# A change to a kernel

A Trainium2 kernel in Tile. Each change is traced through the code before it is run; then its result is given, and at the end why.

## The inputs

From the reference program:

~~~python
D_MODEL = 1024
BATCH = 1
SEQ = 2048
DEPTH = 1
GRID_W = 64
CTX_LEN = 256
EPS = 1e-6
MLA_HEADS = 4
MLA_Q_LORA = 256
MLA_KV_LORA = 128
MLA_NOPE = 128
MLA_ROPE = 64
MLA_V = 128
MLA_WIDTH = MLA_HEADS * MLA_V
ROPE_BASE = 10000.0
ATTN_BLOCK = 128
HG_HEADS = 4
HG_K = 128
HG_V = 64
HG_WIDTH = HG_HEADS * HG_V
HG_CHUNK = 64
FN_GROUPS = 4
FN_GROUP_DIM = 64
FN_WIDTH = FN_GROUPS * FN_GROUP_DIM
MIX_WIDTH = MLA_WIDTH + HG_WIDTH + FN_WIDTH
FFN_HIDDEN = -(-8 * D_MODEL // (3 * 256)) * 256
O_CQ = 0
O_CKV = O_CQ + MLA_Q_LORA
O_KR = O_CKV + MLA_KV_LORA
O_HQ = O_KR + MLA_ROPE
O_HFF = O_HQ + HG_HEADS * HG_K
O_HFB = O_HFF + HG_HEADS * HG_K
O_HI = O_HFB + HG_HEADS * HG_K
O_HG = O_HI + HG_WIDTH
O_FN = O_HG + HG_WIDTH
IN_WIDTH = O_FN + FN_WIDTH
kernel_name = 'hybrid_mla_hgrn2_fnet_dit'
_drawn_inputs = setup_inputs
def setup_inputs(seed: int = 0) -> dict:
    key = jax.random.key(seed)
    ks = jax.random.split(key, 20)
    f32 = jnp.float32
    def nrm(k, shape, scale):
        return jax.random.normal(k, shape, f32) * scale
    def gain(k, shape):
        return 1.0 + 0.02 * jax.random.normal(k, shape, f32)
    return {
        'x': nrm(ks[0], (BATCH, SEQ, D_MODEL), 1.0),
        'c': nrm(ks[1], (BATCH, D_MODEL), 1.0),
        'ctx': nrm(ks[2], (BATCH, CTX_LEN, D_MODEL), 1.0),
        'c_ctx': nrm(ks[3], (D_MODEL,), 1.0),
        'w_mod': nrm(ks[4], (DEPTH, D_MODEL, 6 * D_MODEL), D_MODEL ** -0.5),
        'b_mod': nrm(ks[5], (DEPTH, 6 * D_MODEL), 0.02),
        'norm1_g': gain(ks[6], (DEPTH, D_MODEL)),
        'norm2_g': gain(ks[7], (DEPTH, D_MODEL)),
        'w_in': nrm(ks[8], (DEPTH, D_MODEL, IN_WIDTH), D_MODEL ** -0.5),
        'q_norm_g': gain(ks[9], (DEPTH, MLA_Q_LORA)),
        'w_uq': nrm(ks[10], (DEPTH, MLA_Q_LORA, MLA_HEADS * (MLA_NOPE + MLA_ROPE)), MLA_Q_LORA ** -0.5),
        'kv_norm_g': gain(ks[11], (DEPTH, MLA_KV_LORA)),
        'w_ukv': nrm(ks[12], (DEPTH, MLA_KV_LORA, MLA_HEADS * (MLA_NOPE + MLA_V)), MLA_KV_LORA ** -0.5),
        'lb_param': nrm(ks[13], (DEPTH, 2, HG_HEADS * HG_K), 1.0),
        'hg_norm_g': gain(ks[14], (DEPTH, HG_WIDTH)),
        'w_fourier': nrm(ks[15], (DEPTH, FN_WIDTH, FN_WIDTH), FN_WIDTH ** -0.5),
        'w_out': nrm(ks[16], (DEPTH, MIX_WIDTH, D_MODEL), MIX_WIDTH ** -0.5),
        'w_gate_up': nrm(ks[17], (DEPTH, D_MODEL, 2 * FFN_HIDDEN), D_MODEL ** -0.5),
        'w_down': nrm(ks[18], (DEPTH, FFN_HIDDEN, D_MODEL), FFN_HIDDEN ** -0.5),
        'final_norm_g': gain(ks[19], (D_MODEL,)),
    }
def setup_inputs(seed=0):
    import zlib
    import numpy as np
    out = dict(_drawn_inputs(seed))
    spreads = {}
    factors = {'ctx': 8.0,
     'norm1_g': 7.032,
     'norm2_g': 13.646,
     'q_norm_g': 24.172,
     'kv_norm_g': 27.106,
     'hg_norm_g': 21.642,
     'final_norm_g': 22.835}
    for name, (base, spread) in spreads.items():
        noise = np.random.default_rng([zlib.crc32(name.encode()), seed]).standard_normal(out[name].shape)
        drawn = base * np.exp(spread * noise) if base else spread * noise
        out[name] = __import__('jax').numpy.asarray(drawn.astype(out[name].dtype))
    for name, factor in factors.items():
        out[name] = (out[name] * factor).astype(out[name].dtype)
    return out
~~~

## The kernel

This version passes the check below. Parts that the changes do not touch are left out, as marked.

~~~python
import math
from contextlib import ExitStack
import numpy as np
import concourse.bass as bass
import concourse.tile as tile
from concourse import mybir
from concourse._compat import with_exitstack
F32 = mybir.dt.float32
F32R = mybir.dt.float32r
U8 = mybir.dt.uint8
AF = mybir.ActivationFunctionType
ALU = mybir.AluOpType
AX = mybir.AxisListType
PSUM = bass.MemoryType.PSUM
DRAM = bass.MemoryType.DRAM
P = 128
D = 1024
KT = D // P
SEQ = 2048
CTX = 256
NTOK = SEQ + CTX
TB = 512
NB = SEQ // TB
EPS = 1e-6
HID = 2816
HT = HID // P
NKEY = NTOK // P
C_CKV, C_KR, C_HQ, C_HFF, C_HFB, C_HI, C_HG, C_FN = 256, 384, 448, 960, 1472, 1984, 2240, 2496
V_C, V_CC, V_N1, V_N2, V_BM, V_LB, V_QG, V_ROWS = 0, 8, 16, 24, 32, 80, 88, 90
def strided(t, offset, dims):
    a = t[:]
    return bass.AP(tensor=a.tensor, offset=a.offset + offset, ap=[list(a.ap[0])] + [list(d) for d in dims])
# ... lines 33 to 38 left out
):
    nc = tc.nc
    pe, act, dve, pool, sp = nc.tensor, nc.scalar, nc.vector, nc.gpsimd, nc.sync
    dram = ctx.enter_context(tc.tile_pool(name="dram", bufs=1, space=DRAM))
    const = ctx.enter_context(tc.tile_pool(name="const", bufs=1))
    mlap = [dram.tile([CTX if b == NB else TB, 512], F32, name=f"mlap{b}") for b in range(NB + 1)]
    wts = dram.tile([P, 4096], F32, name="wts")
    dsbs = [dram.tile([4, P, 4, 64], F32, name=f"dsbs{b}") for b in range(NB + 1)]
    uva = dram.tile([NB - 1, TB, 512], F32, name="uva")
    uvz = dram.tile([TB, 512], F32, name="uvz")
    gates = [dram.tile([TB, 256], F32, name=f"gates{b}") for b in range(NB)]
    qbs = [dram.tile([4, P, TB], F32, name=f"qbs{b}") for b in range(NB)]
    os_ = [dram.tile([TB, 256], F32, name=f"os{b}") for b in range(NB)]
    mixt = [dram.tile([D, TB], F32, name=f"mixt{b}") for b in range(NB)]
    def hi(eng, dst, src):
        if eng is pool:
            pool.tensor_scalar(dst, src, 1.0, 0.0, ALU.mult, ALU.add)
        elif eng is act:
            act.copy(dst, src)
        else:
            dve.tensor_copy(dst, src)
    def lo(dst, src, h, eng=None):
        (eng or dve).tensor_tensor(dst, src, h, ALU.subtract)
    def mm3(ps, ah, al, bh, bl, first, last):
        pe.matmul(ps, ah, bl, start=first, stop=False)
        pe.matmul(ps, ah, bh, start=False, stop=False)
        pe.matmul(ps, al, bh, start=False, stop=last)
    ident = const.tile([P, P], F32, name="ident")
    sp.dma_start(ident, k_ident)
    half = const.tile([P, 16], F32, name="half")
    dve.memset(half, -0.5)
    vecs = const.tile([P, V_ROWS], F32, name="vecs")
    modt = const.tile([P, 2, 16], F32, name="modt")
    mod2t = const.tile([P, 16], F32, name="mod2t")
    gain1 = const.tile([P, 2, 8], F32, name="gain1")
    gain2 = const.tile([P, 8], F32, name="gain2")
    lbt = const.tile([P, 8], F32, name="lbt")
    omlb = const.tile([P, 8], F32, name="omlb")
    csil = const.tile([P, 16], F32, name="csil")
    qg = const.tile([P, 2], F32, name="qg")
    fbs = const.tile([P, 4, NKEY], F32, name="fbs")
    ones = const.tile([P, P], F32, name="ones")
    dve.memset(ones, 1.0)
    def rstd(rp, ssq, n, scale, name):
        m = rp.tile([P, 16], F32, tag="rs_m", name=name + "m")
        r = rp.tile([P, 16], F32, tag="rs_r", name=name + "r")
        pool.tensor_scalar(m[:, :n], ssq, scale, EPS, ALU.mult, ALU.add)
        pool.tensor_tensor(r[:, :n], m[:, :n], half[:, :n], ALU.pow)
        return r
    with ExitStack() as ph:
        pad = ph.enter_context(tc.tile_pool(name="p0pad", bufs=1))
        pad.tile([P, 112 * 256], F32, name="pad0")
        pl = ph.enter_context(tc.tile_pool(name="p0", bufs=1, reuse_waits="tile"))
        wpl = ph.enter_context(tc.tile_pool(name="p0w", bufs=3, reuse_waits="tile"))
        ps0 = ph.enter_context(tc.tile_pool(name="p0ps", bufs=1, reuse_waits="tile", space=PSUM))
        rows = pl.tile([V_ROWS, P], F32, name="rows")
# ... lines 95 to 104 left out
        pst = ps0.tile([P, V_ROWS], F32, name="pst")
# ... lines 106 to 109 left out
        le = pl.tile([P, 8], F32, name="le")
        ls = pl.tile([P, 8], F32, name="ls")
# ... lines 112 to 117 left out
        pm = [ps0.tile([2, 512], F32, name=f"pm{n}") for n in range(4)]
        cv = csil.rearrange("p (w k) -> p k w", w=2)
        for kt in range(KT):
            wt = wpl.tile([P, 2048], F32, name="wt")
# ... lines 122 to 124 left out
        mrow = pl.tile([2, 2048], F32, name="mrow")
        for n in range(4):
            (act.copy if n % 2 else dve.tensor_copy)(mrow[:, n * 512:(n + 1) * 512], pm[n])
        pmt = ps0.tile([P, 16, 2], F32, name="pmt")
        for f in range(16):
# ... lines 130 to 133 left out
    with ExitStack() as ph:
        b4 = ph.enter_context(tc.tile_pool(name="p1b4", bufs=4, reuse_waits="tile"))
        e2 = ph.enter_context(tc.tile_pool(name="p1e2", bufs=2, reuse_waits="tile"))
        ea = ph.enter_context(tc.tile_pool(name="p1ea", bufs=1, reuse_waits="tile"))
        wp = ph.enter_context(tc.tile_pool(name="p1w", bufs=2, reuse_waits="tile"))
        xmp = ph.enter_context(tc.tile_pool(name="p1xm", bufs=9, reuse_waits="tile"))
        odd = ph.enter_context(tc.tile_pool(name="p1odd", bufs=1, reuse_waits="tile"))
        cp = ph.enter_context(tc.tile_pool(name="p1c", bufs=1, reuse_waits="tile"))
        b1 = ph.enter_context(tc.tile_pool(name="p1b1", bufs=1, reuse_waits="tile"))
        b2 = ph.enter_context(tc.tile_pool(name="p1b2", bufs=2, reuse_waits="tile"))
        e1 = ph.enter_context(tc.tile_pool(name="p1e1", bufs=1, reuse_waits="tile"))
        eb = ph.enter_context(tc.tile_pool(name="p1eb", bufs=1, reuse_waits="tile"))
        hp = [ph.enter_context(tc.tile_pool(name="p1even", bufs=1, reuse_waits="tile")), odd]
        pss = ph.enter_context(tc.tile_pool(name="p1pss", bufs=2, reuse_waits="tile", space=PSUM))
        psm = ph.enter_context(tc.tile_pool(name="p1psm", bufs=4, reuse_waits="tile", space=PSUM))
        ps1 = ph.enter_context(tc.tile_pool(name="p1ps1", bufs=1, reuse_waits="tile", space=PSUM))
        masks = cp.tile([P, 5, TB], U8, name="masks")
        maskf = b1.tile([P, 5, P], F32, tag="kt", name="maskf")
# ... lines 152 to 154 left out
        kvg = eb.tile([P, 128], F32, name="kvg")
        sp.dma_start(kvg, kv_norm_g[0:1, :].to_broadcast([P, 128]))
        cwh = e1.tile([P, 2, 512], F32R, name="cwh")
        cwl = e1.tile([P, 2, 512], F32R, name="cwl")
        bd = e1.tile([P, 2, P], F32, tag="zh", name="bd")
        sp.dma_start(bd, k_dft64.rearrange("s p q -> p s q"))
        wf = e1.tile([P, 2, 256], F32, tag="zl", name="wf")
        sp.dma_start(wf, w_fourier[0].rearrange("(k p) n -> p k n", p=P))
        for k in range(2):
            pcw = psm.tile([P, 512], F32, tag="mm", name="pcw")
# ... lines 165 to 169 left out
        for h in range(4):
            state[h] = b2.tile([P, 64], F32, tag=f"S{h}", bufs=6, name=f"S{h}_i")
            dve.memset(state[h], 0.0)
        blocks = [(ctx_in[0], 1, 0, CTX, NB)] + [(x[0], 0, b * TB, TB, b) for b in range(NB)]
        def load_w(cols, n, k0, nk, eng):
            raw = wp.tile([P, 1536], F32, tag="wraw", bufs=3, name="wraw")
            wh = wp.tile([P, 1536], F32R, tag="wh", name="wh")
            wl = wp.tile([P, 1536], F32R, tag="wl", name="wl")
            rv = raw[:, :nk * n].rearrange("p (k n) -> p k n", k=nk)
            o = 0
            for s, wd in cols:
                sp.dma_start(rv[:, :, o:o + wd],
                             w_in[0, k0 * P:(k0 + nk) * P, s:s + wd].rearrange("(k p) n -> p k n", p=P))
                o += wd
            hi(eng, wh[:, :nk * n], raw[:, :nk * n])
            lo(wl[:, :nk * n], raw[:, :nk * n], wh[:, :nk * n])
            return (wh[:, :nk * n].rearrange("p (k n) -> p k n", k=nk),
                    wl[:, :nk * n].rearrange("p (k n) -> p k n", k=nk))
        def pieces(n):
            step = min(4, 1536 // n)
            return [(k0, min(step, KT - k0)) for k0 in range(0, KT, step)]
        def prep(blk):
            src, w, t0, T, bi = blk
            nt = T // P
            xs = []
            ssq = e2.tile([P, 4], F32, tag="ssq", name="ssq")
            for t in range(nt):
                xt = b4.tile([P, D], F32, tag="xt", name="xt")
                sp.dma_start(xt, src[t0 + t * P:t0 + (t + 1) * P, :])
                junk = ea.tile([P, D], mybir.dt.bfloat16, tag="junk", name="junk")
                act.activation(junk, xt, AF.Square, accum_out=ssq[:, t:t + 1])
                xs.append(xt)
            r = rstd(e2, ssq[:, :nt], nt, 1.0 / D, "rx")
            for t in range(nt):
                dve.tensor_scalar(xs[t], xs[t], r[:, t:t + 1], None, ALU.mult)
            xh, xl = [], []
            for k in range(KT):
                pt = ps1.tile([P, TB], F32, tag="tp", name="ptx")
                for t in range(nt):
                    pe.transpose(pt[:, t * P:(t + 1) * P], xs[t][:, k * P:(k + 1) * P], ident)
                xm = e2.tile([P, TB], F32, tag="xmt", name="xmt")
                act.activation(xm[:, :T], pt[:, :T], AF.Identity, bias=modt[:, w, k:k + 1], scale=gain1[:, w, k:k + 1])
                h = xmp.tile([P, TB], F32R, tag="xh", name="xh")
                l = xmp.tile([P, TB], F32R, tag="xl", name="xl")
                hi(pool, h[:, :T], xm[:, :T])
                lo(l[:, :T], xm[:, :T], h[:, :T])
                xh.append(h)
                xl.append(l)
            return xh, xl
        def token_major(xm, blk, cols):
            T = blk[3]
            n = sum(wd for _, wd in cols)
            acc = [psm.tile([P, 512], F32, tag="mm", name="acc") for _ in range(T // P)]
            for k0, nk in pieces(n):
                wh, wl = load_w(cols, n, k0, nk, pool if T == TB else act)
                for k in range(nk):
                    kk = k0 + k
                    for t in range(T // P):
                        ts = slice(t * P, (t + 1) * P)
                        mm3(acc[t][:, :n], xm[0][kk][:, ts], xm[1][kk][:, ts], wh[:, k, :], wl[:, k, :],
                            kk == 0, kk == KT - 1)
            return acc
        def feature_major(xm, blk, cols):
            T = blk[3]
            n = sum(wd for _, wd in cols)
            acc = [psm.tile([P, TB], F32, tag="mm", name="accf") for _ in range(n // P)]
            for k0, nk in pieces(n):
                wh, wl = load_w(cols, n, k0, nk, pool if T == TB else act)
                for k in range(nk):
                    kk = k0 + k
                    for f in range(n // P):
                        fs = slice(f * P, (f + 1) * P)
                        mm3(acc[f][:, :T], wh[:, k, fs], wl[:, k, fs], xm[0][kk][:, :T], xm[1][kk][:, :T],
                            kk == 0, kk == KT - 1)
            return acc
        def hgrn(blk, h, acc, vt):
            lat = blk[1] == 0
            T = blk[3]
            nch = T // P
            bi = blk[4]
            ch0 = 4 * bi
            hs = slice(h * 64, (h + 1) * 64)
            if lat:
                pq, pff, pfb = acc
            else:
                pff, pfb = acc
            f3 = hp[h % 2].tile([P, 3, T], F32, tag="f3", name="f3")
            act.activation(f3[:, 0, :], pff[:, :T], AF.Sigmoid)
            act.activation(f3[:, 1, :], pfb[:, :T], AF.Sigmoid)
            for d in range(2):
                i = d * 4 + h
                pool.tensor_scalar(f3[:, d, :], f3[:, d, :], omlb[:, i:i + 1], lbt[:, i:i + 1], ALU.mult, ALU.add)
            k2 = hp[h % 2].tile([P, 2, T], F32, tag="k2", name="k2")
            pool.tensor_scalar(k2, f3[:, 0:2, :], -1.0, 1.0, ALU.mult, ALU.add)
            if lat:
                pool.tensor_scalar(f3[:, 2, :], f3[:, 0, :], 1.0, 0.0, ALU.mult, ALU.add)
                q = hp[h % 2].tile([P, T], F32, tag="q", name="q")
                act.activation(q, pq[:, :T], AF.Sigmoid)
                dve.tensor_tensor(q, pq[:, :T], q, ALU.mult)
                q2 = hp[h % 2].tile([P, 2, T], F32, tag="q2", name="q2")
                dve.tensor_tensor(q2, f3[:, 1:3, :], strided(q, 0, [[0, 2], [1, T]]), ALU.mult)
                kd = b1.tile([P, T], F32, tag="kd", name="kd")
                dve.tensor_tensor(kd, k2[:, 0, :], k2[:, 1, :], ALU.add)
                pr = b1.tile([P, TB], F32, tag="pr", name="pr")
            tt = f3
            ns = 3 if lat else 2
            m = 1
            while m < P:
                npair = T // (2 * m)
                nb = T // m
                if lat and m <= 16:
                    ku = b2.tile([P, T], F32, tag="ku", name="ku")
                    act.copy(strided(ku, 0, [[2 * m, npair], [m, 2], [1, m]]),
                             strided(k2, 0, [[2 * m, npair], [T + m, 2], [1, m]]))
                    psl = pss.tile([P, TB], F32, tag="hs", name="psl")
                    for cc in range(nch):
# ... lines 286 to 288 left out
                    if m == 1:
                        act.copy(pr, psl)
                    else:
                        dve.copy_predicated(pr, masks[:, {2: 0, 4: 1, 8: 2, 16: 3}[m], :], psl)
                elif lat:
                    if m == 32:
                        pf = pss.tile([P, TB], F32, tag="hs", name="pfin")
# ... lines 296 to 298 left out
                    for cc in range(nch):
                        for pp in range(64 // m):
                            a = pp * 2 * m
                            g = cc * P + a
                            pe.matmul(pf[a:a + m, g + m:g + 2 * m], k2[:, 0, g:g + m], q2[:, 1, g + m:g + 2 * m],
                                      start=True, stop=True, tile_position=(0, a))
                            pe.matmul(pf[a + m:a + 2 * m, g:g + m], k2[:, 1, g + m:g + 2 * m], q2[:, 0, g:g + m],
                                      start=True, stop=True, tile_position=(0, a + m))
                kv = strided(k2, 0, [[2 * m, npair], [T + m, 2], [1, m]])
                dve.tensor_tensor(kv, kv, strided(tt, 1, [[2, npair], [nb - 1, 2], [0, m]]), ALU.mult)
                if lat:
                    qv = strided(q2, 0, [[2 * m, npair], [T + m, 2], [1, m]])
                    dve.tensor_tensor(qv, qv, strided(tt, nb + 1, [[2, npair], [nb - 1, 2], [0, m]]), ALU.mult)
                nt_ = b1.tile([P, 3, npair], F32, tag=f"tt{m}", name=f"tt{m}")
# ... lines 313 to 317 left out
            kt = b1.tile([P, 2, 4, P], F32, tag="kt", name="kt")
            for d in range(2):
                pk = ps1.tile([P, TB], F32, tag="tp", name="pk")
                for cc in range(nch):
                    pe.transpose(pk[:, cc * P:(cc + 1) * P], k2[:, d, cc * P:(cc + 1) * P], ident)
                (act.copy if d else dve.tensor_copy)(kt[:, d, :nch, :], pk[:, :T].rearrange("p (c k) -> p c k", k=P))
            pd = ps1.tile([P, 2, 4, 64], F32, tag="ho", name="pd")
            for d in range(2):
                for cc in range(nch):
                    pe.matmul(pd[:, d, cc, :], kt[:, d, cc, :], vt[:, cc, hs], start=True, stop=True)
            dsb = b2.tile([P, 4, 64], F32, tag="dsb", name="dsb")
            act.copy(dsb[:, :nch, :], pd[:, 1, :nch, :])
            act.dma_start(dsbs[bi][h, :, :nch, :], dsb[:, :nch, :])
            sts = []
            for cc in range(nch):
                sts.append(state[h])
                sn = b2.tile([P, 64], F32, tag=f"S{h}", bufs=6, name=f"S{h}")
                dve.scalar_tensor_tensor(sn, state[h], tt[:, 0, cc:cc + 1], pd[:, 0, cc, :], ALU.mult, ALU.add)
                state[h] = sn
            if lat:
                dve.copy_predicated(pr, masks[:, 4, :], pf)
                act.dma_start(qbs[bi][h], q2[:, 0, :])
                po = ps1.tile([P, 2, 4, 64], F32, tag="ho", name="po")
                for cc in range(nch):
                    cs = slice(cc * P, (cc + 1) * P)
                    pe.matmul(po[:, 0, cc, :], pr[:, cs], vt[:, cc, hs], start=True, stop=False)
                    pe.matmul(po[:, 0, cc, :], q2[:, 1, cs], sts[cc], start=False, stop=True)
                ot = b2.tile([P, 4, 64], F32, tag="ot", name="ot")
                act.copy(ot, po[:, 0, :, :])
                act.dma_start(os_[bi][:, hs].rearrange("(c p) n -> p c n", p=P), ot)
        def fourier_in(xm, blk):
            acc = feature_major(xm, blk, [(C_FN, 256)])
            zh = e1.tile([P, 2, TB], F32R, tag="zh", name="zh")
            zl = e1.tile([P, 2, TB], F32R, tag="zl", name="zl")
            for f in range(2):
                hi(act, zh[:, f, :], acc[f])
                lo(zl[:, f, :], acc[f], zh[:, f, :])
            for t in range(4):
                ts = slice(t * P, (t + 1) * P)
                pu = psm.tile([P, 512], F32, tag="mm", name="pu")
                for f in range(2):
                    mm3(pu, zh[:, f, ts], zl[:, f, ts], cwh[:, f, :], cwl[:, f, :], f == 0, f == 1)
                uv = e1.tile([P, 512], F32, tag="uv", bufs=2, name="uv")
                act.copy(uv, pu)
                sp.dma_start((uva[blk[4]] if blk[4] < NB - 1 else uvz)[t * P:(t + 1) * P, :], uv)
        def attention_in(xm, blk):
            _, w, t0, T, bi = blk
            lat = w == 0
            nt = T // P
            c0 = 0 if lat else C_CKV
            acc = token_major(xm, blk, [(c0, 448 - c0)])
            pt = ea.tile([P, 4, 448], F32, tag="pt", name="pt")
            sq = e2.tile([P, 2, 4], F32, tag="sq", name="sq")
            for t in range(nt):
                act.copy(pt[:, t, c0:448], acc[t][:, :448 - c0])
                junk = ea.tile([P, D], mybir.dt.bfloat16, tag="junk", name="junk2")
                if lat:
                    act.activation(junk[:, :256], pt[:, t, 0:256], AF.Square, accum_out=sq[:, 0, t:t + 1])
                act.activation(junk[:, 256:384], pt[:, t, 256:384], AF.Square, accum_out=sq[:, 1, t:t + 1])
            rq = rstd(e2, sq[:, 0, :], 4, 1.0 / 256, "rq") if lat else None
            rk = rstd(e2, sq[:, 1, :nt], nt, 1.0 / 128, "rk")
            for t in range(nt):
                if lat:
                    dve.tensor_scalar(pt[:, t, 0:256], pt[:, t, 0:256], rq[:, t:t + 1], None, ALU.mult)
                dve.scalar_tensor_tensor(pt[:, t, 256:384], pt[:, t, 256:384], rk[:, t:t + 1], kvg, ALU.mult, ALU.mult)
            if lat:
                rope = ea.tile([P, 2, 4, 64], F32, tag="rope", name="rope")
                for s in range(2):
                    sp.dma_start(rope[:, s], k_rope[s, t0:t0 + TB, :].rearrange("(c p) n -> p c n", p=P))
                ra = eb.tile([P, 4, 64], F32, tag="ra", name="ra")
                rb = eb.tile([P, 4, 64], F32, tag="rb", name="rb")
                kr = pt[:, :, 384:448]
                dve.tensor_tensor(ra, kr, rope[:, 0], ALU.mult)
                krv = kr.rearrange("p c (a s n) -> p c a s n", a=2, s=2)
                rbv = rb.rearrange("p c (a s n) -> p c a s n", a=2, s=2)
                snv = rope[:, 1].rearrange("p c (a s n) -> p c a s n", a=2, s=2)
                for s in range(2):
                    dve.tensor_tensor(rbv[:, :, :, s, :], krv[:, :, :, 1 - s, :], snv[:, :, :, s, :], ALU.mult)
                dve.tensor_tensor(kr, ra, rb, ALU.add)
            sp.dma_start(mlap[bi][:, c0:448].rearrange("(c p) n -> p c n", p=P), pt[:, :nt, c0:448])
            sp.dma_start(mlap[bi][:, 448:512].rearrange("(c p) n -> p c n", p=P), pt[:, :nt, 384:448])
        def attention_weights():
            dve.tensor_scalar(qg, vecs[:, V_QG:V_QG + 2], 1.0 / math.sqrt(192.0), None, ALU.mult)
            uq = ea.tile([P, 2, 4, 192], F32, tag="pt", name="uq")
            sp.dma_start(uq, w_uq[0].rearrange("(k p) (h n) -> p k h n", p=P, h=4))
            ukv = e1.tile([P, 4, 2, P], F32, tag="zh", name="ukv")
            sp.dma_start(ukv, w_ukv[0].rearrange("p (h s n) -> p h s n", h=4, s=2))
            def parts(src, shape, o):
                h = e1.tile([P, 512], F32R, tag="uv", bufs=2, name="wph")
                hv = h.rearrange("p (a h n) -> p a h n", a=shape[0], h=shape[1])
                hi(act, hv, src)
                sp.dma_start(wts[:, o:o + 512], h.bitcast(F32))
                l = e1.tile([P, 512], F32R, tag="uv", bufs=2, name="wpl")
                lv = l.rearrange("p (a h n) -> p a h n", a=shape[0], h=shape[1])
                for a in range(shape[0]):
                    lo(lv[:, a], src[:, a], hv[:, a])
                sp.dma_start(wts[:, o + 512:o + 1024], l.bitcast(F32))
            parts(uq[:, :, :, 128:192], (2, 4), 2048)
            parts(strided(ukv, P, [[0, 1], [2 * P, 4], [1, P]]), (1, 4), 3072)
            wabv = wts[:].rearrange("p (x n) -> p x n", n=P)
            for h in range(4):
                pt = pss.tile([P, 512], F32, tag="hs", name="ptw")
                pe.transpose(pt[:, 0:P], ukv[:, h, 0, :], ident)
                for k in range(2):
                    pe.transpose(pt[:, P * (k + 1):P * (k + 2)], uq[:, k, h, 0:128], ident)
                wt = ea.tile([P, 3, P], F32, tag="rope", name="wtt")
                dve.tensor_copy(wt, pt[:, 0:384].rearrange("p (a b) -> p a b", a=3))
                pw = pss.tile([P, 512], F32, tag="hs", name="ptw2")
                for k in range(2):
                    pe.matmul(pw[:, k * P:(k + 1) * P], wt[:, k + 1, :], wt[:, 0, :], start=True, stop=True)
                pwv = pw[:, 0:256].rearrange("p (k n) -> p k n", k=2)
                wh = eb.tile([P, 2, P], F32R, tag="ra", name="wah")
                wl = eb.tile([P, 2, P], F32R, tag="rb", name="wal")
                hi(act, wh, pwv)
                lo(wl, pwv, wh)
                for k in range(2):
                    sp.dma_start(wabv[:, k * 4 + h, :], wh[:, k, :].bitcast(F32))
                    sp.dma_start(wabv[:, 8 + k * 4 + h, :], wl[:, k, :].bitcast(F32))
        xm = prep(blocks[0])
        for n, blk in enumerate(blocks):
            _, w, t0, T, bi = blk
            lat = w == 0
            nt = T // P
            acc = token_major(xm, blk, [(C_HI, 512 if lat else 256)])
            vt = hp[(n + 1) % 2].tile([P, 4, 256], F32, tag="vt", name="vt")
            for t in range(nt):
                dve.tensor_copy(vt[:, t, :], acc[t][:, 0:256])
                if lat:
                    gt = hp[0].tile([P, 256], F32, tag="gt", bufs=2, name="gt")
# ... lines 447 to 449 left out
            end = n + 1 == len(blocks)
            if end:
                attention_in(xm, blk)
            for h in range(4):
                if h == 2 and n == 0:
                    attention_weights()
                if h == 3 and not end:
                    nxm = prep(blocks[n + 1])
                cols = [(C_HFF + h * P, P), (C_HFB + h * P, P)]
                if lat:
                    cols = [(C_HQ + h * P, P)] + cols
                accf = feature_major(xm, blk, cols)
                hgrn(blk, h, accf, vt)
            if not end:
                attention_in(xm, blk)
            if lat:
                fourier_in(xm, blk)
            if n + 1 < len(blocks):
                xm = nxm
    gpool = ctx.enter_context(tc.tile_pool(name="gpool", bufs=1, side="right", reuse_waits="tile"))
    g1b = gpool.tile([P, D], F32, name="g1b")
    g2b = gpool.tile([P, D], F32, name="g2b")
    tail = ctx.enter_context(ExitStack())
    tailps = ctx.enter_context(ExitStack())
    with ExitStack() as ph:
        vp = tail.enter_context(tc.tile_pool(name="p3v", bufs=1, side="right", reuse_waits="tile"))
        qp1 = ph.enter_context(tc.tile_pool(name="p3q1", bufs=1, reuse_waits="tile"))
        qp2 = ph.enter_context(tc.tile_pool(name="p3q2", bufs=2, reuse_waits="tile"))
        cp = ph.enter_context(tc.tile_pool(name="p3c", bufs=1, reuse_waits="tile"))
        psp = tailps.enter_context(tc.tile_pool(name="p3psp", bufs=2, reuse_waits="tile", space=PSUM))
        pso = tailps.enter_context(tc.tile_pool(name="p3pso", bufs=1, reuse_waits="tile", space=PSUM))
        wvh = vp.tile([P, 4, P], F32R, name="wvh")
        wvl = vp.tile([P, 4, P], F32R, name="wvl")
        ckh = vp.tile([P, NKEY, P], F32R, name="ckh")
        ckl = vp.tile([P, NKEY, P], F32R, name="ckl")
        wpeh = cp.tile([P, 2, 256], F32R, name="wpeh")
        wpel = cp.tile([P, 2, 256], F32R, name="wpel")
        wabh = cp.tile([P, 2, 4, P], F32R, name="wabh")
        wabl = cp.tile([P, 2, 4, P], F32R, name="wabl")
        kth = cp.tile([P, NTOK], F32R, name="kth")
        ktl = cp.tile([P, NTOK], F32R, name="ktl")
        kp = cp.tile([P, NTOK], F32R, name="kp")
        def keys(g):
            kv = qp2.tile([P, 2, 256], F32, tag=f"q{g // 2 % 4}", name="kv")
# ... lines 494 to 496 left out
            pt = ps1.tile([P, 512], F32, tag=f"p{'ab'[g // 2 % 2]}{g // 4 % 2}", name="ptk")
# ... lines 498 to 505 left out
        def queries(b):
            t0 = b * TB
            qp = qp1.tile([P, 4, 4, 2, 64], F32, tag="qp", name="qp")
            cq = qp1.tile([P, 4, 256], F32, tag="cq", name="cq")
            sp.dma_start(cq, mlap[b][:, 0:256].rearrange("(c p) n -> p c n", p=P))
            rope = qp1.tile([P, 2, 4, 64], F32, tag="rope", name="rope3")
            for s in range(2):
                sp.dma_start(rope[:, s], k_rope[s, t0:t0 + TB, :].rearrange("(c p) n -> p c n", p=P))
            ch = qp1.tile([P, 2, TB], F32R, tag="ch", name="ch")
            cl = qp1.tile([P, 2, TB], F32R, tag="cl", name="cl")
            heads = [None] * 4
            def normed(k):
                pt = psp.tile([P, 512], F32, tag="pt", name="ptq")
                for t in range(4):
                    pe.transpose(pt[:, t * P:(t + 1) * P], cq[:, t, k * P:(k + 1) * P], ident)
                cs = qp0.tile([P, TB], F32, tag="cs", name="cs")
                dve.tensor_scalar(cs, pt, qg[:, k:k + 1], None, ALU.mult)
                hi(pool, ch[:, k], cs)
                lo(cl[:, k], cs, ch[:, k])
            def rotated(t):
                pa = psp.tile([P, 512], F32, tag="pt", name="ptp")
                ts = slice(t * P, (t + 1) * P)
                for k in range(2):
                    mm3(pa[:, :256], ch[:, k, ts], cl[:, k, ts], wpeh[:, k], wpel[:, k], k == 0, k == 1)
                ra = qp0.tile([P, 4, 64], F32, tag="ra3", name="ra3")
                rb = qp0.tile([P, 4, 64], F32, tag="rb3", name="rb3")
                pv = pa[:, :256].rearrange("p (h n) -> p h n", h=4)
                dve.tensor_tensor(ra, pv, strided(rope, t * 64, [[0, 4], [1, 64]]), ALU.mult)
                for a in range(2):
                    for s in range(2):
                        o1, o2 = a * 32 + s * 16, a * 32 + (1 - s) * 16
                        dve.tensor_tensor(rb[:, :, o1:o1 + 16], pv[:, :, o2:o2 + 16],
                                          strided(rope, 256 + t * 64 + o1, [[0, 4], [1, 16]]), ALU.mult)
                for s in range(2):
                    pool.tensor_tensor(qp[:, t, :, s, :], ra, rb, ALU.add)
            def absorbed(h):
                heads[h] = [qp2.tile([P, TB], F32R, tag=f"q{i}", name=f"q{i}") for i in range(4)]
                pa = psp.tile([P, 512], F32, tag="pt", name="pta")
                for k in range(2):
                    mm3(pa, wabh[:, k, h, :], wabl[:, k, h, :], ch[:, k], cl[:, k], k == 0, k == 1)
                hi(act, heads[h][0], pa)
                lo(heads[h][1], pa, heads[h][0])
            def turned(h):
                pt = psp.tile([P, 512], F32, tag="pt", name="ptp2")
                for t in range(4):
                    pe.transpose(pt[:, t * P:(t + 1) * P], qp[:, t, h].rearrange("p s n -> p (s n)"), ident)
                hi(act, heads[h][2], pt)
                lo(heads[h][3], pt, heads[h][2])
            first = [lambda k=k: normed(k) for k in range(2)] + [lambda t=t: rotated(t) for t in range(4)]
            return first, [[lambda h=h: absorbed(h), lambda h=h: turned(h)] for h in range(4)], heads
        with ExitStack() as early:
            zp = early.enter_context(tc.tile_pool(name="p2z", bufs=1, side="right", reuse_waits="tile"))
            zi = [early.enter_context(tc.tile_pool(name=f"p2z{i}", bufs=1, side="right", reuse_waits="tile")) for i in range(4)]
            ps1 = early.enter_context(tc.tile_pool(name="p2ps1", bufs=1, side="right", reuse_waits="tile", space=PSUM))
            zs = {}
            def sums(late):
                for i in range(4):
                    g = zp.tile([P, 4, 512], F32, tag="g4", bufs=2, name="g4")
                    sp.dma_start(g[:, 0:3, :], uva[:, i * P:(i + 1) * P, :].rearrange("j p n -> p j n"))
                    sp.dma_start(g[:, 3, :], uvz[i * P:(i + 1) * P, :])
                    if late:
# ... lines 567 to 569 left out
                        z = strided(g, 0, [[1024, 2], [1, 512]])
                    else:
                        dve.tensor_tensor(g[:, 0:2, :], g[:, 0:2, :], g[:, 2:4, :], ALU.add)
                        dve.tensor_tensor(g[:, 2, :], g[:, 0, :], g[:, 1, :], ALU.add)
                        dve.tensor_tensor(g[:, 3, :], g[:, 0, :], g[:, 1, :], ALU.subtract)
                        z = g[:, 2:4, :]
                    h = zi[i].tile([P, 2, 512], F32R, tag="zh", name=f"zh{i}")
                    l = zi[i].tile([P, 2, 512], F32R, tag="zl", name=f"zl{i}")
# ... lines 578 to 580 left out
            qp0 = ph.enter_context(tc.tile_pool(name="p3q0", bufs=1, reuse_waits="tile"))
# ... lines 582 to 591 left out
            rp = ph.enter_context(tc.tile_pool(name="p3r", bufs=2, reuse_waits="tile"))
            bf = early.enter_context(tc.tile_pool(name="p2f", bufs=1, reuse_waits="tile"))
            yt = [bf.tile([P, SEQ], F32, name=f"yt{f}") for f in range(2)]
            def spectrum(off, n, parts, at, nf, mirrored):
                pa = [ps1.tile([P, 512], F32, tag=f"pa{f}", name=f"pa{f}") for f in range(2)]
                pb = [ps1.tile([P, 512], F32, tag=f"pb{f}", name=f"pb{f}") for f in range(2)]
                for i in range(4):
                    tbs = []
                    step = 2 * n if n <= 258 else n
                    for q in range(0, 2 * n, step):
                        tr = bf.tile([P, 516], F32, tag="tr", bufs=2, name="tr")
                        th = bf.tile([P, 516], F32R, tag="th", bufs=3, name="th")
                        tl = bf.tile([P, 516], F32R, tag="tl", bufs=3, name="tl")
# ... lines 605 to 607 left out
                        tbs += [(th[:, j:j + n], tl[:, j:j + n]) for j in range(0, step, n)]
                    zh, zl = zs[i]
                    for q, (which, ct, st) in enumerate(parts):
                        for f in range(2):
                            for acc, base, tb in ((pa[f], 0, ct), (pb[f], 256, st)):
                                fs = slice(base + f * P, base + (f + 1) * P)
                                mm3(acc[:, :n], zh[:, which, fs], zl[:, which, fs], tbs[tb][0], tbs[tb][1],
                                    i == 0 and q == 0, i == 3 and q == len(parts) - 1)
                for f in range(2):
                    front = strided(yt[f], at, [[4, nf]])
# ... lines 618 to 629 left out
        b4 = tail.enter_context(tc.tile_pool(name="p3b4", bufs=4, side="right", reuse_waits="tile"))
        tp = tail.enter_context(tc.tile_pool(name="p3t", bufs=1, side="right", reuse_waits="tile"))
        b1 = ph.enter_context(tc.tile_pool(name="p3b1", bufs=1, reuse_waits="tile"))
        b2 = ph.enter_context(tc.tile_pool(name="p3b2", bufs=2, reuse_waits="tile"))
        pss = ph.enter_context(tc.tile_pool(name="p3pss", bufs=5, side="right", reuse_waits="tile", space=PSUM))
        hgb = b1.tile([P, 256], F32, name="hgb")
        sp.dma_start(hgb, hg_norm_g[0:1, :].to_broadcast([P, 256]))
        bstate = rp.tile([P, 4, 64], F32, tag="sb", bufs=3, name="sb_i")
        dve.memset(bstate, 0.0)
        back = {"s": bstate}
        def fetch(b, cc):
            ds = rp.tile([P, 4, 64], F32, tag="ds", name="ds")
# ... lines 642 to 645 left out
            qb = rp.tile([P, 4, P], F32, tag="qb", name="qb")
            sp.dma_start(qb, qbs[b][:, :, ts].rearrange("h p t -> p h t"))
            o = rp.tile([P, 256], F32, tag="o", name="o")
            sp.dma_start(o, os_[b][ts, :])
            gt = rp.tile([P, 256], F32, tag="gt", name="gt2")
# ... lines 651 to 654 left out
        def readout(i):
# ... lines 656 to 660 left out
            if b < NB:
                ts = slice(cc * P, (cc + 1) * P)
                qb, o, gt = more
                po = psp.tile([P, 512], F32, tag="pt", name="po2")
# ... lines 665 to 667 left out
            sn = rp.tile([P, 4, 64], F32, tag="sb", bufs=3, name="sb")
# ... lines 669 to 673 left out
            sq = b1.tile([P, 256], F32, tag="sq2", name="sq2")
            pool.tensor_tensor(sq, o, o, ALU.mult)
            ss = b2.tile([P, 4], F32, tag="ss", name="ss")
            dve.tensor_reduce(ss, sq.rearrange("p (h v) -> p h v", v=64), AX.X, ALU.add)
            r = rstd(b2, ss, 4, 1.0 / 64, "rh")
            sg = b1.tile([P, 256], F32, tag="sg2", name="sg2")
# ... lines 680 to 683 left out
            def turned():
                pt = psp.tile([P, 512], F32, tag="pt", name="ptr2")
                for f in range(2):
                    pe.transpose(pt[:, f * P:(f + 1) * P], sg[:, f * P:(f + 1) * P], ident)
                ht = b2.tile([P, 2, P], F32, tag="ht", name="ht")
                act.copy(ht, pt[:, 0:256].rearrange("p (f t) -> p f t", f=2))
                sp.dma_start(mixt[b][512:768, ts].rearrange("(f p) t -> p f t", p=P), ht)
            return turned
        def score_bank(u, j):
# ... lines 693 to 696 left out
            if j == 0:
                u["mx"] = rp.tile([P, 16], F32, tag="mx", bufs=4, name="mx")
                u["p"] = b4.tile([P, NTOK], F32, tag="p", name="p")
                u["s"] = []
            s = pss.tile([P, 512], F32, tag="sc", name="sc")
# ... lines 702 to 712 left out
        def turn(ps, g):
            pt = psp.tile([P, 2, 256], F32, tag="pt", name="ptv")
            for i in range(2):
                for u in range(2):
                    pe.transpose(pt[:, i, u * P:(u + 1) * P], ps[u]["p"][:, (2 * g + i) * P:(2 * g + i + 1) * P], ident)
            th = tp.tile([P, 2, 256], F32R, tag="pth", bufs=4, name="pth")
            tl = tp.tile([P, 2, 256], F32R, tag="ptl", bufs=4, name="ptl")
            hi(act, th, pt)
            lo(tl, pt, th)
            return th, tl
        def gather(po, c0, g, t):
            for i in range(2):
                k = 2 * g + i
                mm3(po[:, c0:c0 + 256], ckh[:, k, :], ckl[:, k, :], t[0][:, i, :], t[1][:, i, :],
                    k == 0, k == NKEY - 1)
        def weights(u):
            pr = psp.tile([P, 512], F32, tag="pt", name="ptrc")
            for t in range(4):
                pe.transpose(pr[:, t * P:(t + 1) * P], strided(u["rc"], t, [[0, P]]), ident)
            u["rb"] = tp.tile([P, TB], F32, tag="rbc", name="rbc")
            act.copy(u["rb"], pr)
        def finish(b, h, po, rb):
            on = tp.tile([P, TB], F32, tag="on", name="on")
            dve.tensor_tensor(on, po, rb, ALU.mult)
            oh = tp.tile([P, TB], F32R, tag="oh", name="oh")
            ol = tp.tile([P, TB], F32R, tag="ol", name="ol")
            hi(pool, oh, on)
            lo(ol, on, oh)
            def values():
                pv = psp.tile([P, 512], F32, tag="pt", name="ptvu")
                mm3(pv, wvh[:, h], wvl[:, h], oh, ol, True, True)
                at = tp.tile([P, TB], F32, tag="at", bufs=2, name="at")
                act.copy(at, pv)
                (act if b * 4 + h == 15 else sp).dma_start(mixt[b][h * P:(h + 1) * P, :], at)
            return values
        def modulation(j, n):
# ... lines 749 to 751 left out
            def part(k0):
                if k0 == 0:
                    st["acc"] = b1.tile([P, 512], F32, tag="macc", name="macc")
                acc = st["acc"]
                for kt in range(k0, k0 + 2):
                    wt = b2.tile([P, 512], F32, tag="wm", name="wm")
                    sp.dma_start(wt, w_mod[0, kt * P:(kt + 1) * P, col:col + 512])
                    if kt == 0:
                        dve.tensor_scalar(acc, wt, csil[:, 0:1], None, ALU.mult)
                    else:
                        dve.scalar_tensor_tensor(acc, wt, csil[:, kt:kt + 1], acc, ALU.mult, ALU.add)
            def total():
                acc = st["acc"]
                pb = psp.tile([P, 512], F32, tag="pt", name="pb")
                if dst is not None:
                    bb = b2.tile([P, 512], F32, tag="wm", name="bb")
# ... lines 768 to 776 left out
        LAG = 2
# ... lines 778 to 805 left out
        for b in range(NB):
            nxt = None
            for h in range(4):
# ... lines 809 to 818 left out
                po = pso.tile([P, TB], F32, tag="po", name="po3")
                rc = tp.tile([P, 4], F32, tag="rc", bufs=2, name="rc")
# ... lines 821 to 830 left out
    with ExitStack() as ph:
        b2 = ph.enter_context(tc.tile_pool(name="p5b2", bufs=2, reuse_waits="tile"))
        hp = ph.enter_context(tc.tile_pool(name="p5h", bufs=13, reuse_waits="tile"))
        psd = ph.enter_context(tc.tile_pool(name="p5psd", bufs=4, side="right", reuse_waits="tile", space=PSUM))
        def split_w(loads, n):
            raw = b2.tile([P, 2048], F32, tag="wr", name="wr")
            h = b2.tile([P, 2048], F32R, tag="wh5", name="wh5")
            l = b2.tile([P, 2048], F32R, tag="wl5", name="wl5")
            for dst, src in loads(raw):
                sp.dma_start(dst, src)
            hi(pool, h[:, :n], raw[:, :n])
            lo(l[:, :n], raw[:, :n], h[:, :n])
            return h, l
        def hidden_pair():
            return (hp.tile([P, TB], F32R, tag="hh", name="hh"),
                    hp.tile([P, TB], F32R, tag="hl", name="hl"))
        def rows_by_cols(ah, al, w, kts, evac):
            last = len(kts) - 1
            for n in range(2):
                acc = [psd.tile([P, 512], F32, tag="dn", name="dn") for _ in range(4)]
                for i0 in range(0, len(kts), 4):
                    ni = min(4, len(kts) - i0)
                    def loads(raw):
                        return [(raw[:, :ni * 512].rearrange("p (k n) -> p k n", k=ni),
                                 w[kts[i0] * P:(kts[i0] + ni) * P, n * 512:(n + 1) * 512]
                                 .rearrange("(k p) n -> p k n", p=P))]
# ... lines 857 to 865 left out
        def add_gated(xs, gb):
            def evac(t, n, acc):
                ns = slice(n * 512, (n + 1) * 512)
                dve.tensor_tensor(acc, acc, gb[:, ns], ALU.mult)
                dve.tensor_tensor(xs[t][:, ns], acc, xs[t][:, ns], ALU.add)
            return evac
        def mean_squares(xs):
            sq = b2.tile([P, 4], F32, tag="sq5", name="sq5")
            for t in range(4):
                junk = b1.tile([P, D], mybir.dt.bfloat16, tag="junk5", name="junk5")
                act.activation(junk, xs[t], AF.Square, accum_out=sq[:, t:t + 1])
            return rstd(b2, sq, 4, 1.0 / D, "r5")
        def final(b, xs):
            add = add_gated(xs, g2b)
            sq = b2.tile([P, 4, 2], F32, tag="sq5f", name="sq5f")
            rs = b2.tile([P, 4, 2], F32, tag="rs5f", name="rs5f")
            def evac(t, n, acc):
                add(t, n, acc)
                junk = b1.tile([P, D], mybir.dt.bfloat16, tag="junk5", name="junk5f")
# ... lines 885 to 899 left out
        def mixed(b):
            mh, ml = [], []
            for k in range(KT):
                raw = b2.tile([P, TB], F32, tag="mr", name="mr")
                sp.dma_start(raw, mixt[b][k * P:(k + 1) * P, :])
                h, l = hidden_pair()
                hi(act, h, raw)
                lo(l, raw, h)
                mh.append(h)
                ml.append(l)
            return mh, ml
        def project(b, m):
            xs = []
            for t in range(4):
                xt = b1.tile([P, D], F32, tag="xt5", bufs=8, name="xt5")
                sp.dma_start(xt, x[0, b * TB + t * P:b * TB + (t + 1) * P, :])
                xs.append(xt)
            rows_by_cols(m[0], m[1], w_out[0], list(range(KT)), add_gated(xs, g1b))
            return xs
        def second_norm(xs):
# ... lines 920 to 922 left out
            for t in range(4):
                y = b1.tile([P, D], F32, tag="xn5", bufs=4, name="xn5")
                pool.tensor_scalar(y, xs[t], r[:, t:t + 1], 1.0, ALU.mult, ALU.mult)
                xn.append(y)
            for k in range(KT):
                pt = psg.tile([P, TB], F32, tag="gu", name="pt5")
                for t in range(4):
                    pe.transpose(pt[:, t * P:(t + 1) * P], xn[t][:, k * P:(k + 1) * P], ident)
                xo = b1.tile([P, TB], F32, tag="sg", bufs=3, name="xo")
                act.activation(xo, pt, AF.Identity, bias=mod2t[:, k:k + 1], scale=gain2[:, k:k + 1])
                h = xp.tile([P, TB], F32R, tag="x2h", name="x2h")
                l = xp.tile([P, TB], F32R, tag="x2l", name="x2l")
# ... lines 935 to 939 left out
        def gate_up(x2, j0, nj):
            xh, xl = x2
            hh, hl = [], []
            for j in range(j0, j0 + nj):
                def loads(raw):
                    rv = raw.rearrange("p (g k n) -> p g k n", g=2, k=KT)
                    return [(rv[:, g], w_gate_up[0, :, g * HID + j * P:g * HID + (j + 1) * P]
                             .rearrange("(k p) n -> p k n", p=P)) for g in range(2)]
# ... lines 948 to 951 left out
                for g in range(2):
                    acc = psg.tile([P, TB], F32, tag="gu", name="gu")
# ... lines 954 to 956 left out
                sg = b1.tile([P, TB], F32, tag="sg", bufs=3, name="sg")
# ... lines 958 to 965 left out
        HH = HT // 2
# ... lines 967 to 973 left out
        xp = ph.enter_context(tc.tile_pool(name="p5x", bufs=8, reuse_waits="tile"))
        b1 = ph.enter_context(tc.tile_pool(name="p5b1", bufs=1, reuse_waits="tile"))
        cp = ph.enter_context(tc.tile_pool(name="p5c", bufs=1, reuse_waits="tile"))
        psg = ph.enter_context(tc.tile_pool(name="p5psg", bufs=4, reuse_waits="tile", space=PSUM))
        fgb = cp.tile([P, D], F32, name="fgb")
# ... lines 979 to 993 left out
_INS = ['x', 'c', 'ctx', 'c_ctx', 'w_mod', 'b_mod', 'norm1_g', 'norm2_g', 'w_in', 'q_norm_g', 'w_uq', 'kv_norm_g',
# ... lines 995 to 1010 left out
    rope = np.stack([np.cos(ang), np.sin(ang) * sign]).astype(f32)
# ... lines 1012 to 1015 left out
    def table(fn, n):
        return fn(2 * np.pi * ((tt * n[None, :]) % SEQ) / SEQ) / math.sqrt(SEQ * 64)
# ... lines 1018 to 1021 left out
_OUTS = [((1, SEQ, D), 'float32')]
def kernel(**inputs):
# ... lines 1024 to 1027 left out
    for name, a in [(n, inputs[n]) for n in _INS] + list(constants().items()):
        a = np.ascontiguousarray(a)
        arrays[f"in_{name}_dram"] = a
        args.append(nc.dram_tensor(f"in_{name}_dram", a.shape, mybir.dt.from_np(a.dtype), kind="ExternalInput").ap())
    for i, (shape, dtype) in enumerate(_OUTS):
        dt = mybir.dt.from_np(np.dtype(dtype))
        args.append(nc.dram_tensor(f"out_{i}_dram", shape, dt, kind="ExternalOutput").ap())
# ... lines 1035 to 1039 left out
~~~

## The check

Each version is built for the chip and then run in the instruction-level simulator with its race detector on. The run must end, and the outputs must be finite and agree with the reference within bounds. A version can fail by a data race, a semaphore race, a deadlock, NaN or inf, wrong values, a read of memory that it has not written, or a refusal by the build. The simulator fills memory that was never written with NaN and refuses most reads of bytes that still belong to an earlier tile. Tile gives a tile its slot at its first write; tiles of one tag take their slots in the order in which the code first writes them, while other ready work may be reordered; a deadlock over slots is found when the kernel is built. The race detector takes semaphore waits and drains, with what follows from them, as order. Queue order serves between TensorE's matmuls and transposes, except in the row-tile case below; on another engine it does not order a compute instruction's write after an earlier compute instruction's read, whatever the distance. It also counts as data races, when nothing orders them, two engines on one PSUM bank and 32-partition quadrant, reads included; two matmuls from different row tiles of one tiling mode into one bank and quadrant; and two Pool instructions in which different Q7 cores both read or both write the same 16 partitions, the cores being counted from each operand's start partition. A wait on an engine's compute instruction covers its earlier compute instructions. Most reads of SBUF or PSUM bytes last written under another tensor's name are refused, padding included.

## Change 1, to the kernel above

~~~diff
--- before.py
+++ after.py
@@ -209,8 +209,18 @@
                     pe.transpose(pt[:, t * P:(t + 1) * P], xs[t][:, k * P:(k + 1) * P], ident)
                 xm = e2.tile([P, TB], F32, tag="xmt", name="xmt")
                 act.activation(xm[:, :T], pt[:, :T], AF.Identity, bias=modt[:, w, k:k + 1], scale=gain1[:, w, k:k + 1])
-                h = xmp.tile([P, TB], F32R, tag="xh", name="xh")
-                l = xmp.tile([P, TB], F32R, tag="xl", name="xl")
+                if w == 0:
+                    h = xmp.tile([P, TB], F32R, tag="xh", name="xh")
+                    l = xmp.tile([P, TB], F32R, tag="xl", name="xl")
+                else:
+                    if k % 4 == 0:
+                        ch = e1.tile([P, 1024], F32R, tag=("zh", "zl")[k // 4], name="xch")
+                    if k % 2 == 0 and k < 4:
+                        cl = e1.tile([P, 512], F32R, tag="uv", bufs=2, name="xcl")
+                    if k == 4:
+                        cl = ea.tile([P, 1024], F32R, tag="pt", name="xcl2")
+                    h = ch[:, k % 4 * CTX:(k % 4 + 1) * CTX]
+                    l = cl[:, k % 2 * CTX:(k % 2 + 1) * CTX] if k < 4 else cl[:, (k - 4) * CTX:(k - 3) * CTX]
                 hi(pool, h[:, :T], xm[:, :T])
                 lo(l[:, :T], xm[:, :T], h[:, :T])
                 xh.append(h)
@@ -253,13 +263,17 @@
                 pq, pff, pfb = acc
             else:
                 pff, pfb = acc
-            f3 = hp[h % 2].tile([P, 3, T], F32, tag="f3", name="f3")
+            if lat:
+                f3 = hp[h % 2].tile([P, 3, T], F32, tag="f3", name="f3")
+                k2 = hp[h % 2].tile([P, 2, T], F32, tag="k2", name="k2")
+            else:
+                f3 = ea.tile([P, 2, T], F32, tag="rope", name="f3c")
+                k2 = ea.tile([P, 2, T], F32, tag="junk", name="k2c")
             act.activation(f3[:, 0, :], pff[:, :T], AF.Sigmoid)
             act.activation(f3[:, 1, :], pfb[:, :T], AF.Sigmoid)
             for d in range(2):
                 i = d * 4 + h
                 pool.tensor_scalar(f3[:, d, :], f3[:, d, :], omlb[:, i:i + 1], lbt[:, i:i + 1], ALU.mult, ALU.add)
-            k2 = hp[h % 2].tile([P, 2, T], F32, tag="k2", name="k2")
             pool.tensor_scalar(k2, f3[:, 0:2, :], -1.0, 1.0, ALU.mult, ALU.add)
             if lat:
                 pool.tensor_scalar(f3[:, 2, :], f3[:, 0, :], 1.0, 0.0, ALU.mult, ALU.add)
@@ -433,38 +447,46 @@
                 for k in range(2):
                     sp.dma_start(wabv[:, k * 4 + h, :], wh[:, k, :].bitcast(F32))
                     sp.dma_start(wabv[:, 8 + k * 4 + h, :], wl[:, k, :].bitcast(F32))
-        xm = prep(blocks[0])
-        for n, blk in enumerate(blocks):
+        def values_in(xm, blk, vp):
             _, w, t0, T, bi = blk
-            lat = w == 0
             nt = T // P
-            acc = token_major(xm, blk, [(C_HI, 512 if lat else 256)])
-            vt = hp[(n + 1) % 2].tile([P, 4, 256], F32, tag="vt", name="vt")
+            acc = token_major(xm, blk, [(C_HI, 512 if w == 0 else 256)])
+            vt = vp.tile([P, 4, 256], F32, tag="vt", name="vt")
             for t in range(nt):
                 dve.tensor_copy(vt[:, t, :], acc[t][:, 0:256])
-                if lat:
+                if w == 0:
                     gt = hp[0].tile([P, 256], F32, tag="gt", bufs=2, name="gt")
                     act.activation(gt, acc[t][:, 256:512], AF.Sigmoid)
                     dve.tensor_tensor(gt, acc[t][:, 256:512], gt, ALU.mult)
                     sp.dma_start(gates[bi][t * P:(t + 1) * P, :], gt)
-            end = n + 1 == len(blocks)
+            return vt
+        def head(xm, blk, h, vt):
+            cols = [(C_HFF + h * P, P), (C_HFB + h * P, P)]
+            if blk[1] == 0:
+                cols = [(C_HQ + h * P, P)] + cols
+            hgrn(blk, h, feature_major(xm, blk, cols), vt)
+        xc = prep(blocks[0])
+        vc = values_in(xc, blocks[0], hp[1])
+        xm = prep(blocks[1])
+        for n, blk in enumerate(blocks[1:]):
+            vt = values_in(xm, blk, hp[n % 2])
+            end = n + 1 == NB
             if end:
                 attention_in(xm, blk)
             for h in range(4):
-                if h == 2 and n == 0:
+                if h == 2 and n == 1:
                     attention_weights()
                 if h == 3 and not end:
-                    nxm = prep(blocks[n + 1])
-                cols = [(C_HFF + h * P, P), (C_HFB + h * P, P)]
-                if lat:
-                    cols = [(C_HQ + h * P, P)] + cols
-                accf = feature_major(xm, blk, cols)
-                hgrn(blk, h, accf, vt)
+                    nxm = prep(blocks[n + 2])
+                if n == 0:
+                    head(xc, blocks[0], h, vc)
+                head(xm, blk, h, vt)
+            if n == 0:
+                attention_in(xc, blocks[0])
             if not end:
                 attention_in(xm, blk)
-            if lat:
-                fourier_in(xm, blk)
-            if n + 1 < len(blocks):
+            fourier_in(xm, blk)
+            if not end:
                 xm = nxm
     gpool = ctx.enter_context(tc.tile_pool(name="gpool", bufs=1, side="right", reuse_waits="tile"))
     g1b = gpool.tile([P, D], F32, name="g1b")
~~~

### Trace

1. The hunks, in order.
   - `prep`: for w == 1 the split tiles move from `xmp` ("xh"/"xl", bufs=9) to `e1` "zh" and "zl" (highs), `e1` "uv" (bufs=2, lows k 0..3) and `ea` "pt" (bufs=1, lows k 4..7).
   - `hgrn`: for the context block, `f3` goes to `ea` "rope" and `k2` to `ea` "junk", both bufs=1. The `k2` `tile()` call moves up.
   - Driver: `values_in` and `head` are new functions. Context heads interleave with block 0 heads. `prep(blocks[n + 2])` stands at h == 3. `attention_in(xc, blocks[0])` follows the n == 0 heads. `attention_weights` moves to n == 1. `fourier_in` is unconditional.

2. Shapes of the borrowed slots.
   - "zh"/"zl" hold [P, 2, 512] F32R, 4096 B; `xch` is 1024 x 4 = 4096 B.
   - "uv" is 2048 B; `xcl` is 512 x 4 = 2048 B.
   - "pt" is 4 x 448 x 4 = 7168 B; `xcl2` is 4096 B.
   - "rope" is 2 x 4 x 64 x 4 = 2048 B; `f3c` is 2 x 256 x 4 = 2048 B.
   - "junk" is 1024 bf16 = 2048 B; `k2c` is 2048 B.

   No slot grows, so space is not at issue.

3. Indices in `prep`, CTX = 256.
   - k=0: a new `ch` and `cl`, columns 0:256 of each.
   - k=3: `ch` 768:1024, `cl` (allocated at k=2) 256:512.
   - k=4: a new `ch` on "zl", `cl` = `xcl2`, columns 0:256.
   - k=7: `ch` 768:1024, `cl` 768:1024.

   T = 256 fills each slice. `token_major` reads columns up to 256 for t = 0, 1. Every byte read is written by `hi` on Pool or `lo` on Vector, under its own tile name. The operands are SBUF for both engines, so this is legal.

4. Does the context `hgrn` need row 2 of `f3`? Row 2 is written and read only under `if lat`, and `ns = 2` otherwise. `k2` spans [T + m, 2], inside 2T. The lines that build `nt_` are left out; the printed reads of `tt` stay in rows 0 and 1 for the context. This closes.

5. Can the borrowed x tiles block their own consumers?
   - `xch` on "zh" waits for `bd`, whose readers build `cwh` earlier.
   - Until the context is finished, no other tile of "zh", "zl" or "uv" is asked for: `fourier_in(xm, blk)` comes after `attention_in(xc, blocks[0])`, and `attention_weights` now runs at n == 1.
   - In `attention_in(xc, ...)`, `token_major` reads `xcl2` fully before `act.copy(pt[:, t, c0:448], acc[t]...)` first writes the next "pt" tile. Those are the last reads, so the slot is released.

6. The recurrence order. For each h, `head(xc, blocks[0], h, vc)` precedes `head(xm, blk, h, vt)`, so `state[h]` passes through 2 context chunks and then 4 chunks of block 0, as before. `vc` sits in `hp[1]` "vt" and block 0's `vt` in `hp[0]`. Block 1's goes to `hp[1]` after `vc` is finished with. The tag counts hold.

7. The slots at n == 0, h == 3 need a full walk. The first call is `prep(blocks[2])`. Block 0 of the latents holds 8 of the 9 "xh" slots.
   - k=0 of the new prep takes the ninth "xh" slot.
   - k=1: `ptx` and `xm` are written; `h` waits for release of the old xh[0].
   - k=2: `xm` takes the "xmt" slot freed by k=0 (bufs=2).
   - k=3: `ptx` is written into `ps1` "tp" (bufs=1). Its `xm` needs the k=1 "xmt" slot, held until `hi`/`lo` of k=1. So `ptx` of k=3 keeps "tp".
   - k=4..7 queue for "tp" behind it.

   The old xh[0] is released only after all its readers: `feature_major(xm, ...)` of h=3, `attention_in(xm)` and `fourier_in(xm)`.

8. Can these readers run without anything that needs "tp"? In the old sequence the h=3 accumulators are drained by the sigmoids and the `pq` multiply, the four of `attention_in` by copies into "pt", and `fourier_in` then gets "mm" slots. The `pk` tiles of `hgrn` wait, but nobody's "junk" or "pt" slot waits on them, since `k2` lived in `hp`. The new sequence changes that point, so it is followed separately.

9. `head(xc, blocks[0], 3, vc)`, after `prep(blocks[2])`. Its two accumulators go into `f3c` and are released. `k2c` is written in `ea` "junk" after the prep's `junk` tiles, which are free. Its last readers include `pe.transpose(pk[:, cc * P:(cc + 1) * P], k2[:, d, cc * P:(cc + 1) * P], ident)`. `pk` is tag "tp", first written after `ptx` k=7 in tag order. So `k2c` keeps "junk" until `prep(blocks[2])` has passed k=7.

10. `head(xm, blk, 3, vt)`: three "mm" tiles, read by the sigmoids and the `q` product. `f3` and `k2` are in `hp[1]`, freed by h=1. The accumulators drain; its own `pk` waits behind the context's.

11. `attention_in(xc, blocks[0])`: two "mm" tiles; `act.copy` moves them to the new `pt` tile, so they are released. Then `junk = ea.tile([P, D], ..., tag="junk", name="junk2")` is first written by the Square activation over columns 256:384. "junk" has one slot, held by `k2c` of h=3. So `sq` is not produced, `rstd` and the scaling by `rk` cannot run, and the store of columns 256:448 from `pt` cannot run. The context's `pt` keeps the single `ea` "pt" slot.

12. `attention_in(xm, blk)` for block 0: T // P = 4, so it takes all four "mm" slots. Its matmuls can run. The copies need a new "pt" tile, but that slot is held as in step 11. The four accumulators stay unreleased.

13. `fourier_in(xm, blk)`: `feature_major` asks for `n // P` = 2 "mm" tiles, bufs=4, all held. Its matmuls never read the old xh tiles, so those are never released. The cycle is:
    - xh release needs the fourier matmuls;
    - those need "mm";
    - "mm" needs "pt";
    - "pt" needs "junk";
    - "junk" needs the `pk` transposes;
    - `pk` needs "tp" past `ptx` k=4..7;
    - `ptx` needs "xmt", and so xh release.

14. Is there an escape by reordering? "tp" order is fixed by first writes, and `ptx` of k=4 precedes `pk` in the code. The ninth "xh" slot is already used. "junk", "tp" and "pt" have no `bufs` override and sit in pools of bufs=1. Reordering ready work cannot help, because each member of the chain waits for a slot and not for priority. `load_w` (partly left out) uses "wraw", "wh" and "wl", apart from the chain.

15. Other places, briefly. For n ≥ 1 no context head exists and `k2` is in `hp`, so the old pattern of step 8 holds. `attention_weights` at n == 1, h == 2 comes before that iteration's `prep` and after all context tiles are released. No new PSUM sharing or unwritten read shows.

16. Weighing: the slot cycle of step 13 stands on every schedule and is found while slots are allocated, before any value is computed. No space or legality fault precedes it. The forecast is a deadlock found at build, through `k2c` sitting in the "junk" slot while `pk` queues behind the next block's `ptx`.

Verdict before the run: it deadlocks (chance of passing: 5 in 100).

### Result

The version deadlocked.

~~~text
DeadlockException: Deadlock detected!
Tile xt_3600 (needed by I-3601, InstDMACopy from kernel.py::198) is waiting for a slot of tag 'xt' (without tag= or offset=, a tile's tag is its name) of pool 'p1b4' (bufs=4); all of that tag's slots are held by xt_1791, xt_1795, xt_1799, xt_1803.
Tile xh_1833 (needed by I-1835, InstTensorScalarPtr from kernel.py::55) is waiting for a slot of tag 'xh' (without tag= or offset=, a tile's tag is its name) of pool 'p1xm' (bufs=9); all of that tag's slots are held by xh_1822, xh_472, xh_483, xh_494, xh_505, xh_516, xh_527, xh_538, xh_549.
Tile ptx_1859 (needed by I-1860, InstMatmult from kernel.py::209) is waiting for a slot of tag 'tp' of pool 'p1ps1' (bufs=1); all of that tag's slots are held by ptx_1848.
Tile xmt_1853 (needed by I-1854, InstActivation from kernel.py::211) is waiting for a slot of tag 'xmt' (without tag= or offset=, a tile's tag is its name) of pool 'p1e2' (bufs=2); all of that tag's slots are held by xmt_1831, xmt_1842.
Tile tt64_2219 (needed by I-2220, InstTensorTensor from kernel.py::328) is waiting for a slot of tag 'tt64' (without tag= or offset=, a tile's tag is its name) of pool 'p1b1' (bufs=1); all of that tag's slots are held by tt64_1993.
Tile junk2_2334 (needed by I-2335, InstActivation from kernel.py::390) is waiting for a slot of tag 'junk' of pool 'p1ea' (bufs=1); all of that tag's slots are held by k2c_1968.
Tile pt_2465 (needed by I-2467, InstTensorCopy from kernel.py::386) is waiting for a slot of tag 'pt' (without tag= or offset=, a tile's tag is its name) of pool 'p1ea' (bufs=1); all of that tag's slots are held by pt_2331.
Tile accf_2510 (needed by I-2518, InstMatmult from kernel.py::63) is waiting for a slot of tag 'mm' of pool 'p1psm' (bufs=4); all of that tag's slots are held by acc_2347, acc_2348, acc_2349, acc_2350.
[cut]
~~~

## Trying a fix

Steps 9 to 13 found this fault. The printed part of the cut message shows part of their cycle: k2c_1968 holds "junk" against junk2_2334, pt_2331 blocks pt_2465, acc_2347 to acc_2350 block accf_2510, and xh_1833, xmt_1853 and ptx_1859 wait behind.

~~~diff
--- before.py
+++ after.py
@@ -477,8 +477,8 @@
                 if h == 2 and n == 1:
                     attention_weights()
+                if n == 0:
+                    head(xc, blocks[0], h, vc)
                 if h == 3 and not end:
                     nxm = prep(blocks[n + 2])
-                if n == 0:
-                    head(xc, blocks[0], h, vc)
                 head(xm, blk, h, vt)
             if n == 0:
~~~

The last context head now writes its `pk` tiles before the next block's `ptx`, so `k2c` frees "junk" without waiting for old "xh" slots. Block 0's head 3 still waits for "tp", but its `k2` lies in `hp[1]`, outside the attention and Fourier path. No size or count changes. The remaining risk is a cycle in the cut message or a value fault in left-out lines; both look unlikely. Chance of passing: 86 in 100.

The patched version passed the check.

The pass confirms that placing `head(xc, blocks[0], h, vc)` before `prep(blocks[n + 2])` cures the fault, for the build and the simulator, though the patched version was not run on a chip. The printed part of the message names no `pk` tile, so it does not show the whole cycle: the link from "junk" to "tp" through the `pk` transposes comes from the code. The patch keeps every borrowed slot and gives up the chance for that prep's "tp" and "junk" tiles to go ahead of the last context head's. Returning the context's `k2` to `hp[h % 2]` would cut the "junk" link too, but would undo that line; no run tested it.

## Why change 1 failed

The rule is the stated check: tiles of one tag are first written in the order of the code, and a tile waits while its tag has no free slot. The first kernel also wrote a prep before the head at h == 3, but there `k2` lived in `hp[h % 2]`, so a delayed `pk` held back neither "junk" nor the attention and Fourier work that frees the old "xh" tiles.

On a chip. The build stops while the instructions are being ordered, so no program exists and nothing reaches a chip.

The trace in hindsight. One remark is false: step 14 calls `load_w` partly left out, but its body is printed in full. Its tags are "wraw", "wh" and "wl", as the step says, so the conclusion stands. Step 9 decided the case, by placing `pk` behind `ptx` k=7 in "tp" while `k2c` sits in "junk"; steps 11 to 13 close the ring. Step 10 leaves out one wait, that for "tt64", a side branch of the same blocked context head. The failed build settles the escape asked about in step 14. Step 4 leaned on the left-out lines that build `nt_`, and said so. The pass of the patched version, which keeps those lines of the change, bears out the values and borrowed slots of steps 3 to 6.

To carry over. When a tile moves into a single-slot tag shared with later work, list its last readers and every slot they need, and check whether a prefetch written earlier in the code can hold one of those slots while waiting for the current block to finish.
